# A change to a kernel

A Trainium2 kernel in Tile. Each change is traced through the code before it is run; then its result is given, and at the end why.

## The inputs

From the reference program:

~~~python
D_MODEL = 2048
BATCH = 1
SEQ = 512
DEPTH = 1
GRID_W = 64
CTX_LEN = 256
RWKV_WIDTH = 1024
RWKV_HEAD = 64
RWKV_HEADS = RWKV_WIDTH // RWKV_HEAD
LORA = 64
GN_EPS = 64e-5
ATT_WIDTH = D_MODEL - RWKV_WIDTH
HEAD_DIM = 64
N_HEADS = ATT_WIDTH // HEAD_DIM
KV_HEADS = 4
GROUP = N_HEADS // KV_HEADS
KV_WIDTH = KV_HEADS * HEAD_DIM
WINDOW = 128
BLOCK = 128
ROPE_THETA = 10000.0
NORM_EPS = 1e-6
SHIFT_COLS = 3 * RWKV_WIDTH + 4 * LORA
IN_COLS = SHIFT_COLS + RWKV_WIDTH + ATT_WIDTH + 2 * KV_WIDTH + ATT_WIDTH
kernel_name = "hymba_rwkv7_swa_prefix_dit_block"
_first_inputs = setup_inputs
_narrow_inputs = setup_inputs
~~~

The reference program's inputs, by name, type and shape:

~~~text
x: float32 [1, 512, 2048]
c: float32 [1, 2048]
ctx: float32 [1, 256, 2048]
c_ctx: float32 [2048]
w_ada: float32 [1, 2048, 6144]
b_ada: float32 [1, 6144]
norm_g: float32 [1, 2048]
w_in: float32 [1, 2048, 6912]
mu_shift: float32 [1, 3328]
w0: float32 [1, 2, 1024]
w2: float32 [1, 2, 64, 1024]
a0: float32 [1, 2, 1024]
a2: float32 [1, 2, 64, 1024]
k_k: float32 [1, 1024]
k_a: float32 [1, 1024]
r_k: float32 [1, 16, 64]
ln_x_g: float32 [1, 1024]
ln_x_b: float32 [1, 1024]
q_norm_g: float32 [1, 64]
k_norm_g: float32 [1, 64]
sink: float32 [1, 16]
w_out: float32 [1, 2048, 2048]
~~~

## The kernel

This version passes the check below. Parts that the changes do not touch are left out, as marked.

~~~python
import math
from contextlib import ExitStack
import numpy as np
import concourse.bass as bass
import concourse.tile as tile
from concourse import mybir
from concourse._compat import with_exitstack
F32 = mybir.dt.float32
F32R = mybir.dt.float32r
I32 = mybir.dt.int32
BF16 = mybir.dt.bfloat16
AF = mybir.ActivationFunctionType
ALU = mybir.AluOpType
AX = mybir.AxisListType
PSUM = bass.MemoryType.PSUM
DRAM = bass.MemoryType.DRAM
D = 2048
L = 512
C = 256
T = L + C
KC = D // 128
KAPPA = math.exp(-0.5)
NEG = -1.0e30
def col_tiles():
    r0, k0, v0, lw0, la0, z0, q0, ak0, av0, za0 = 0, 1024, 2048, 3072, 3200, 3328, 4352, 5376, 5632, 5888
    ar = np.arange(128)
    t, lw = [], []
    for d in range(2):
        lw.append(("lwa", d, np.concatenate([lw0 + 64 * d + np.arange(64), la0 + 64 * d + np.arange(64)])))
    for p in range(8):
        t.append(("k", p, k0 + 128 * p + ar))
        t.append(("v", p, v0 + 128 * p + ar))
        if p == 0:
            t += lw
    for j in range(2):
        t.append(("ak", j, ak0 + 128 * j + ar))
        t.append(("av", j, av0 + 128 * j + ar))
    for p in range(8):
        t.append(("r", p, r0 + 128 * p + ar))
        t.append(("zr", p, z0 + 128 * p + ar))
    for p in range(8):
        t.append(("q", p, q0 + 128 * p + ar))
        t.append(("za", p, za0 + 128 * p + ar))
# ... lines 44 to 46 left out
NCTX = 22
NLOCK = 4
MU_KINDS = ("lwa", "k", "v", "r")
def constants():
    f = np.float32
    c = {}
    c["ident"] = np.eye(128, dtype=f)
    bo = np.zeros((128, 128), f)
    bo[:64, :64] = 1
    bo[64:, 64:] = 1
    c["bones"] = bo
    s = np.arange(64)[:, None]
    t = np.arange(64)[None, :]
    m = np.zeros((128, 2, 2, 64), f)
    for d in range(2):
        for h in range(2):
            m[64 * h:64 * h + 64, d, 0] = (s < t) if d == 0 else (s > t)
            m[64 * h:64 * h + 64, d, 1] = (s <= t) if d == 0 else (s >= t)
    c["mar"] = m.reshape(128, 256)
# ... lines 66 to 84 stand in the diff
    c = {}
    rot = np.zeros((128, 128), f)
    for h in range(8):
        for i in range(16):
            if h % 2 == 0:
                rot[16 * (h + 1) + i, 16 * h + i] = -1
            else:
                rot[16 * (h - 1) + i, 16 * h + i] = 1
    c["rot"] = rot
    rows = np.repeat(np.arange(L // 64), 64).astype(f)
    cols = np.tile(np.arange(64), L // 64).astype(f)
    inv = f(10000.0) ** (-np.arange(16, dtype=f) / f(16))
    ar, ac = rows[:, None] * inv, cols[:, None] * inv
    ang = np.concatenate([ar, ar, ac, ac], -1)
    c["cos"] = np.tile(np.cos(ang).T, (2, 1)).astype(f)
    c["sin"] = np.tile(np.sin(ang).T, (2, 1)).astype(f)
    i = np.arange(128)[:, None]
    j = np.arange(128)[None, :]
# ... lines 103 to 109 stand in the diff
    g = {k: np.asarray(v) for k, v in i.items()}
    o = {}
    x = np.concatenate([g["x"][0], g["ctx"][0]], 0)
    o["xh"] = x.reshape(6, 128, KC, 128).transpose(2, 1, 0, 3).reshape(KC, 128, T)
    o["cc"] = np.stack([g["c"][0], g["c_ctx"]], -1).reshape(KC, 128, 2).transpose(1, 0, 2)
    wa = g["w_ada"][0].reshape(KC, 128, 3, D)
    ss = wa[:, :, [1, 0]].reshape(4, 4, 128, 2, KC, 128)
    o["wss"] = ss.transpose(4, 0, 2, 1, 3, 5).reshape(KC, 4, 128, 4, 256)
    o["wga"] = wa[:, :, 2].reshape(8, 2, 128, 4, 512).transpose(3, 0, 2, 1, 4)
    ba = g["b_ada"][0].reshape(3, KC, 128)
    o["wt"] = np.stack([g["w_in"][0][:, c].reshape(KC, 128, 128).transpose(1, 0, 2) for _, _, c in COLS])
    mu = np.stack([g["mu_shift"][0][c] for k, _, c in COLS if k in MU_KINDS], 1)
    par = [mu, ba[1].T, ba[0].T, ba[2].T, g["norm_g"][0].reshape(KC, 128).T]
    for n in ("k_k", "k_a", "r_k", "ln_x_g", "ln_x_b"):
        par.append(g[n][0].reshape(8, 128).T)
    for n in ("a0", "w0"):
        par.append(g[n][0].reshape(2, 8, 128).transpose(2, 1, 0).reshape(128, 16))
    par.append(np.tile(g["q_norm_g"][0], 2)[:, None])
    par.append(np.tile(g["k_norm_g"][0], 2)[:, None])
    par.append(np.broadcast_to(g["sink"][0], (128, 16)))
    o["par"] = np.concatenate(par, 1)
    wz = np.stack([g["w2"][0], g["a2"][0]], 1).reshape(2, 2, 64, 8, 128)
# ... lines 132 to 134 left out
    o["kon"] = np.concatenate([c[n] for n in CONST_NAMES], 1)
    c = attention_constants()
    o["kat"] = np.concatenate([c[n] for n in ATT_NAMES], 1)
    return {k: np.ascontiguousarray(v) for k, v in o.items()}
PAR = {}
_o = 0
for _n, _w in (("mu", 26), ("bsc", 16), ("bsh", 16), ("bga", 16), ("g", 16), ("k_k", 8), ("k_a", 8), ("r_k", 8), ("ln_g", 8),
# ... lines 142 to 144 left out
NPAR = _o
class Body:
# ... lines 147 to 150 left out
    def pool(self, name, stack=None, **kw):
        kw.setdefault("bufs", 1)
        kw.setdefault("reuse_waits", "tile")
        return (stack or self.ctx).enter_context(self.tc.tile_pool(name=name, **kw))
    def t(self, pool, shape, tag, dt=F32, nm=None, **kw):
        self.n += 1
        return pool.tile(list(shape), dt, tag=tag, name=f"{nm or tag}_{self.n}", **kw)
    def run(self):
        nc = self.nc
        self.const_pool = self.pool("const", side="left")
        self.dram = self.pool("scr", space=DRAM, reuse_waits="pool")
# ... lines 162 to 164 left out
    def setup(self):
        nc, a = self.nc, self.a
        cp = self.const_pool
        self.kon = {}
        w = a["kon"].shape[1]
        kon = self.t(cp, (128, w), "kon")
        nc.sync.dma_start(out=kon, in_=a["kon"])
        o = 0
        c = constants()
        for n in CONST_NAMES:
            self.kon[n] = kon[:, o:o + c[n].shape[1]]
            o += c[n].shape[1]
        self.ident = self.kon["ident"]
        par = self.t(cp, (128, NPAR), "par")
        nc.sync.dma_start(out=par, in_=a["par"])
        self.par = {n: par[:, s:e] for n, (s, e) in PAR.items()}
        drv = self.t(cp, (128, 26 * 2 + 16 + 8 * 2 + 16 * 2), "drv")
        self.omm, self.hmu = drv[:, 0:26], drv[:, 26:52]
        self.b1, self.h1, self.h2, self.ha0 = drv[:, 52:68], drv[:, 68:76], drv[:, 76:84], drv[:, 84:100]
        self.hw0 = drv[:, 100:116]
        v = nc.vector
        v.tensor_scalar(self.omm, self.par["mu"], -1.0, 1.0, ALU.mult, ALU.add)
        v.tensor_scalar(self.hmu, self.par["mu"], 0.5, None, ALU.mult)
        v.tensor_scalar(self.b1, self.par["bsc"], 1.0, None, ALU.add)
        v.tensor_scalar(self.h1, self.par["k_a"], 0.5, None, ALU.mult)
# ... lines 190 to 197 stand in the diff
        self.dak = [self.t(d, (128, T), f"dak{p}") for p in range(2)]
        self.dav = [self.t(d, (128, T), f"dav{p}") for p in range(2)]
        self.dmix = [self.t(d, (128, L), f"dmix{p}") for p in range(16)]
        self.dlw = [self.t(d, (128, T), f"dlw{p}") for p in range(2)]
        self.dqf = [self.t(d, (128, L), f"dqf{p}") for p in range(8)]
        self.dkf = [self.t(d, (128, T), f"dkf{p}") for p in range(2)]
        self.dq, self.dr, self.dzr, self.dza = ([self.t(d, (128, L), f"d{n}{p}") for p in range(8)]
                                                for n in ("q", "r", "zr", "za"))
    def rsqrt(self, pool, x, n, bufs=1):
# ... lines 207 to 209 left out
        nc.vector.tensor_scalar(y.bitcast(I32), x.bitcast(I32), -0.5, float(0x5F3759DF), ALU.mult, ALU.add)
        for _ in range(3):
            nc.vector.tensor_tensor(w, y, y, ALU.mult)
            nc.vector.tensor_tensor(w, w, x, ALU.mult)
            nc.vector.tensor_scalar(w, w, -0.5, 1.5, ALU.mult, ALU.add)
            nc.vector.tensor_tensor(y, y, w, ALU.mult)
        return y
    def split(self, src, pool, n):
        nc = self.nc
        hi = self.t(pool, (128, n), "whi", F32R, bufs=self.nw)
        lo = self.t(pool, (128, n), "wlo", F32R, bufs=self.nw)
        nc.scalar.copy(hi, src)
        self.losub(lo, src, hi.bitcast(F32), ALU.subtract)
        return hi, lo
    def phase_a(self):
        nc, a = self.nc, self.a
        es = ExitStack()
        xlat = self.pool("xlat", es, side="right")
        keep = self.pool("keep", es, side="left")
        self.ctx_es = ExitStack()
        xctx = self.pool("xctx", self.ctx_es, side="right")
        self.xh, self.xl, self.ch, self.cl = [], [], [], []
        self.xlat, self.xctx = xlat, xctx
# ... lines 233 to 244 stand in the diff
        self.nunit, self.pipe, self.cnt = 0, [], {}
        e1 = ExitStack()
# ... lines 247 to 263 stand in the diff
        self.run_fill(16)
        self.pipeline(units, wk, pq, (NT - NCTX - 1) * 16)
        e1.close()
        es.close()
    def phase_b(self):
        nc, a = self.nc, self.a
        es = ExitStack()
        self.wpool, self.nw, self.nwf = self.pool("wso", es, side="left"), 2, 3
        mp = self.pool("mix", es, side="right")
        e1 = ExitStack()
        wk = self.pool("atw", e1, side="right")
        pq = self.pool("psT", e1, space=PSUM)
        self.npt = 2
        self.gcol = self.t(mp, (128, 16), "gcol")
        self.mixa = [self.t(mp, (128, L), f"ma{k}") for k in range(8)]
        part = [self.t(mp, (128, L), f"pa{j}") for j in range(KC)]
        mh, ml = [], []
        def halves(x, pool):
            hi, lo = self.t(pool, (128, L), f"mh{len(mh)}", F32R), self.t(pool, (128, L), f"ml{len(ml)}", F32R)
            nc.vector.tensor_copy(hi, x)
            nc.gpsimd.tensor_tensor(lo, x, hi.bitcast(F32), ALU.subtract)
            mh.append(hi)
            ml.append(lo)
        def mms(acc, hi, lo, kc, first, last):
            nc.tensor.matmul(acc, lhsT=hi, rhs=mh[kc], start=first, stop=False)
            nc.tensor.matmul(acc, lhsT=hi, rhs=ml[kc], start=False, stop=False)
            nc.tensor.matmul(acc, lhsT=lo, rhs=mh[kc], start=False, stop=last)
        for k in range(8):
            m = self.t(wk, (128, 1280), "apr", bufs=2)[:, :L]
            nc.scalar.dma_start(out=m, in_=self.dmix[k])
            halves(m, mp)
        self.fill = self.gemm(range(KC), range(2), a["wo"], lambda j: self.t(pq, (128, 512), "acc"), mms,
                              lambda j, acc: nc.scalar.copy(part[j], acc))
        gate = self.gate_cols(wk, pq)
        self.attend(wk, pq, gate, KC * 8)
# ... lines 299 to 301 left out
        e1.close()
        e1 = ExitStack()
        fk = self.pool("fin", e1, side="right")
        pq = self.pool("psO", e1, space=PSUM)
        for k in range(8):
            halves(self.mixa[k], fk)
        def end(j, acc):
            t = self.t(fk, (128, L), "ot", bufs=2)
            nc.vector.tensor_tensor(t, acc, part[j], ALU.add)
            o = self.t(fk, (128, L), "oo", bufs=2)
            nc.scalar.activation(o, t, AF.Identity, scale=self.gcol[:, j:j + 1])
            pending.append((j, o))
        def finish():
            j, o = pending.pop(0)
            xt = self.t(fk, (128, L), "xr", bufs=2)
            nc.scalar.dma_start(out=xt, in_=a["xh"][j][:, 0:L])
            pt = self.t(pq, (128, 512), "pt", bufs=2)
            for t in range(4):
                nc.tensor.transpose(pt[:, 128 * t:128 * t + 128], o[:, 128 * t:128 * t + 128], self.ident)
            y = self.t(fk, (128, L), "oy", bufs=2)
            nc.vector.tensor_tensor(y, pt, xt, ALU.add)
# ... lines 323 to 325 left out
        for i, _ in enumerate(self.gemm(range(KC), (2, 3), a["wo"], lambda j: self.t(pq, (128, 512), "acc", bufs=2),
# ... lines 327 to 330 left out
        e1.close()
        es.close()
    def lockstep(self):
        nc, a = self.nc, self.a
        es = ExitStack()
        lp = self.lp = self.pool("lock", es, side="left")
        pp = self.pool("psL", es, space=PSUM)
# ... lines 338 to 348 left out
        ident = self.ident
# ... lines 350 to 352 left out
        for kc in range(KC):
# ... lines 354 to 356 left out
            for y, t0, nt in x:
                sl = slice(128 * t0, 128 * (t0 + nt))
# ... lines 359 to 365 left out
        ada, s2, xt, wts = {}, {}, {}, {}
# ... lines 367 to 404 left out
        def turn(kc, i):
            if kc >= KC:
                return
            y, t0, nt = xk[kc][i]
            yv = y.rearrange("p (t c) -> p t c", t=nt)
            nc.vector.tensor_tensor(yv, yv, rstd[:, t0:t0 + nt].unsqueeze(2).to_broadcast([128, nt, 128]), ALU.mult)
            pt = self.t(pp, (128, 512), "pt")[:, :128 * nt]
            for t in range(nt):
                nc.tensor.transpose(pt[:, 128 * t:128 * t + 128], y[:, 128 * t:128 * t + 128], ident)
            xt = self.t(lp, (128, L), "xt", bufs=3)[:, :128 * nt]
# ... lines 415 to 418 left out
            nc.gpsimd.tensor_tensor(lo[kc], xt, hi[kc].bitcast(F32), ALU.subtract)
# ... lines 420 to 426 left out
        for kc in range(KC):
            whi, wlo = wts.pop(kc)
            for j in range(NLOCK):
                self.mms(accl[j], accc[j], whi[:, 128 * j:128 * j + 128], wlo[:, 128 * j:128 * j + 128], kc,
# ... lines 431 to 440 left out
        es.close()
    def mms(self, pl, pc, hi, lo, kc, cstart=None):
        nc = self.nc
        st, sp = kc == 0, kc == KC - 1
        cst = st if cstart is None else cstart
        nc.tensor.matmul(pl, lhsT=hi, rhs=self.xh[kc], start=st, stop=False)
# ... lines 447 to 454 left out
    def gemm(self, tiles, hs, w, begin, mms, end):
# ... lines 456 to 470 left out
        for i, (j, h) in enumerate(groups):
# ... lines 472 to 476 left out
            for k in range(4):
                last = h == hs[-1] and k == 3
                mms(acc, hi[:, 128 * k:128 * k + 128], lo[:, 128 * k:128 * k + 128], 4 * h + k,
                    h == hs[0] and k == 0, last)
                if last:
                    end(j, acc)
                yield
    def project(self, js, ps):
        def begin(j):
            return (self.t(ps, (128, 512), "pl", bufs=2),
                    self.t(ps, (128, 256), "pc", bufs=2) if j < NCTX else None)
        def end(j, acc):
            self.evac(j, *acc)
            self.done.add(COLS[j][:2])
        return self.gemm(js, range(4), self.a["wt"], begin,
                         lambda acc, hi, lo, kc, first, last: self.mms(*acc, hi, lo, kc), end)
    def run_fill(self, n):
        for _ in range(n):
            next(self.fill, None)
    def evac(self, j, pl, pc):
        nc = self.nc
# ... lines 498 to 504 stand in the diff
            for p, s, n in segs:
                nc.scalar.activation(o[:, s:s + n], p, AF.Identity, scale=om)
                nc.vector.scalar_tensor_tensor(o[:, s + 1:s + n], p[:, 0:n - 1], hm, o[:, s + 1:s + n], ALU.mult,
                                               ALU.add)
                nc.vector.scalar_tensor_tensor(o[:, s:s + n - 1], p[:, 1:n], hm, o[:, s:s + n - 1], ALU.mult,
                                               ALU.add)
        else:
            for p, s, n in segs:
                nc.scalar.copy(o[:, s:s + n], p)
        if kind == "lwa":
            nc.scalar.activation(o[0:64, :], o[0:64, :], AF.Tanh)
            nc.sync.dma_start(out=self.dlw[i], in_=o)
            for m in range(2):
# ... lines 518 to 526 stand in the diff
        n = T if pc is not None else L
# ... lines 528 to 543 stand in the diff
        ntt = n // 128
        gen = lambda nm: self.t(wk, (128, 512), "g", bufs=self.ngen, nm=nm)
# ... lines 546 to 559 stand in the diff
        s.whi = self.t(wk, (128, 512), "wzh", F32R)
        s.wlo = self.t(wk, (128, 512), "wzl", F32R)
        nc.scalar.copy(s.whi, w)
        nc.gpsimd.tensor_tensor(s.wlo, w, s.whi.bitcast(F32), ALU.subtract)
        yield
        kkp = self.par["k_k"][:, p:p + 1]
        sq = gen("sq")[:, :n]
        nc.scalar.activation(sq, s.k, AF.Square, scale=kkp)
        pn = self.t(ps, (128, 512), "pt", bufs=self.npt, nm="pn")
# ... lines 569 to 578 left out
        pk = self.t(ps, (128, 512), "pt", bufs=self.npt, nm="pinv")
        for t in range(ntt):
            ix = self.t(wk, (128, 128), "invx", bufs=2)
            nc.scalar.copy(ix.rearrange("p (h c) -> p h c", h=2),
                                  inv[:, 2 * t:2 * t + 2].unsqueeze(2).to_broadcast([128, 2, 64]))
            nc.tensor.transpose(pk[:, 128 * t:128 * t + 128], ix, self.ident)
        nc.vector.scalar_tensor_tensor(s.kk, s.k, kkp, pk[:, :n], ALU.mult, ALU.mult)
        yield
    def pipeline(self, units, wk, ps, nfill):
        n = len(units)
        pr = None
        st = {}
        left = nfill
        for i in range(n + 2):
            def seq():
                nonlocal pr
                if 0 <= i - 2:
                    u = st.pop(i - 2)
                    yield from self.levels(u, wk, ps)
                    yield from self.scan(u, wk, ps)
                    if u.seg == 2:
                        yield from self.rwkv_out(u.p, u.pr, wk, ps)
                if i < n:
                    p, seg = units[i]
                    if seg < 2:
                        pr = type("Pair", (), {})()
                        yield from self.pair(pr, p, wk, ps, seg > 0)
                    st[i] = type("Unit", (), {})()
                    yield from self.prep(st[i], p, pr, seg, wk, ps)
            par = self.solve(st[i - 1], wk, ps) if 0 < i <= n else iter(())
            if i < n:
                p, seg = units[i]
                need = {("r", p)} if seg else {("k", p), ("v", p)}
                while not need <= self.done:
                    self.run_fill(1)
                    left -= 1
            m = left // (n + 2 - i)
            left -= m
            self.weave(seq(), par, m, (units[0][1], i >= 2, i < n, units[min(i, n - 1)][1]))
# ... lines 618 to 624 stand in the diff
                self.run_fill(1)
                f += 1
            while q < npar and q * total < c * npar * 1.6:
                next(par, None)
                q += 1
        self.cnt[key] = max(c, 1)
        while f < nfill or q < npar:
# ... lines 632 to 634 left out
            for _ in range(2):
                next(par, None)
                q += 1
        for _ in par:
            pass
    def prep(self, s, p, pr, seg, wk, ps):
        nc = self.nc
        s.p, s.pr, s.seg = p, pr, seg
        lat = seg > 0
        nf = 2 if lat else 1
        n = 256
        s.t0 = {0: (0, 0), 1: (0, 256), 2: (256, 0)}[seg]
        tmp = lambda tag, shape=(128, n), **kw: self.t(wk, shape, tag, **kw)
# ... lines 648 to 665 stand in the diff
                yield
            sg, a = th
            nc.gpsimd.tensor_scalar(sg, sg, 0.5, 0.5, ALU.mult, ALU.add)
            nc.vector.tensor_tensor_scan(sg, self.kon["rm"], sg, 0.0, ALU.mult, ALU.add)
            en, ez = tmp("en", (128, 4, 65), bufs=self.ntm), tmp("ez", (128, 4, 65), bufs=self.ntm)
            for x, sc in ((en, -KAPPA), (ez, KAPPA)):
                nc.gpsimd.memset(x[:, :, 0:1], 1.0)
# ... lines 673 to 679 left out
            k, kk = pr.k[:, o], pr.kk[:, o]
            hk = tmp("hk", bufs=self.ntm)
            nc.scalar.activation(hk, a, AF.Identity, scale=self.h1[:, p:p + 1], bias=self.h2[:, p:p + 1])
            kd = pr.kds[:, o] if seg == 1 else hk
            nc.vector.tensor_tensor(kd, hk, k, ALU.mult)
            nc.gpsimd.tensor_tensor(bk[:, d, :, 1 - d, :], ch(kd), ip, ALU.mult)
            if seg == 2:
                nc.gpsimd.tensor_tensor(pr.kds[:, o], pr.kds[:, o], kd, ALU.add)
            nc.vector.scalar_tensor_tensor(a, a, 1.0, kk, ALU.add, ALU.mult)
            nc.vector.scalar_tensor_tensor(bk[:, d, :, d, :], ch(a), -0.5, ip, ALU.mult, ALU.mult)
            nc.vector.tensor_tensor(kr[:, d, :, 0, :], ch(kk), pex, ALU.mult)
# ... lines 691 to 698 stand in the diff
            pb_ = pt("pab")
# ... lines 700 to 706 stand in the diff
                pa = pt("pa")
                pav = pa.rearrange("p (c d f t) -> p c d f t", c=cpb, d=2, f=nf)
                for c in range(c0, c0 + cpb):
                    for d in range(2):
                        nc.tensor.matmul(pav[:, c - c0, d], lhsT=bk[H[e], d, c], rhs=kr[H[e], d, c], start=True,
                                         stop=True)
                m = mar if lat else mar[:, :, 0:1, :]
                nc.vector.tensor_tensor(s.ar[:, e, c0:c0 + cpb].rearrange("p c d f t -> p c (d f) t"),
                                        pav.rearrange("p c d f t -> p c (d f) t"),
                                        m.rearrange("p d f t -> p (d f) t").unsqueeze(1).to_broadcast(
                                            [128, cpb, 2 * nf, 64]), ALU.mult)
                yield
        self.relay_out(s)
        s.kb = tmp("kb", (128, 2, 2, 4, 64), bufs=self.nper)
        for e in range(2):
            pk = pt("pkb")
            for d in range(2):
                for c in range(4):
                    o = 64 * (4 * d + c)
                    nc.tensor.transpose(pk[:, o:o + 64], bk[H[e], d, c], self.ident[H[e], H[e]])
            nc.scalar.copy(s.kb[:, :, e], pk.rearrange("p (d c t) -> p d c t", d=2, c=4))
            yield
        s.uv = tmp("uv", (128, 4, 2, 2, 64), bufs=self.nper)
        for d in range(2):
            pv = pt("pv")
            for c in range(4):
                t = s.t0[d] + 64 * c
                if d == 0:
                    nc.tensor.transpose(pv[:, 128 * c:128 * c + 128], pr.v[:, t:t + 128], self.ident)
                else:
# ... lines 737 to 784 stand in the diff
        R = [slice(32 * i, 32 * i + 32) for i in range(4)]
# ... lines 786 to 818 stand in the diff
                                    self.kon["i64"][H[d], 128:160].unsqueeze(1).to_broadcast([64, 8, 32]), ALU.add)
        yield
# ... lines 821 to 827 stand in the diff
    def scan(self, s, wk, ps):
        nc = self.nc
        p, pr, seg = s.p, s.pr, s.seg
        lat = seg > 0
        if seg == 1:
            pr.py = self.t(ps, (128, 512), "py", bufs=1)
            nc.tensor.matmul(pr.py, lhsT=self.zb[:, 0:128], rhs=self.zb, start=True, stop=False, skip_group_check=True)
        if lat:
            pyv = pr.py.rearrange("p (t w) -> p t w", t=4)
# ... lines 837 to 843 stand in the diff
            sc = (None if i == 0 else s.pc[:, 0, i - 1:i], s.pc[:, 1, cs[1]:cs[1] + 1])
            pu = pu_("pu")
            for e in range(2):
                for d in range(2):
                    nc.tensor.matmul(pu[H[d], 64 * e:64 * e + 64], lhsT=s.ar[H[1 - d], e, cs[d], d, 0, :],
                                     rhs=s.uv[H[1 - d], cs[d], d, e, :], start=e == 0, stop=st is None and e == 1,
                                     skip_group_check=True, tile_position=(64 * (1 - d), 64 * d))
            mb = None
            if st is not None:
                mb = self.t(wk, (128, 2, 2, 64), "mb", bufs=2)
                for d in range(2):
                    src = st[:, d].unsqueeze(1).to_broadcast([128, 2, 64])
                    if sc[d] is None:
                        nc.vector.tensor_tensor(mb[:, d], src, bm, ALU.mult)
                    else:
                        nc.vector.scalar_tensor_tensor(mb[:, d], src, sc[d], bm, ALU.mult, ALU.mult)
                for d in range(2):
                    nc.tensor.matmul(pu[H[d]], lhsT=s.kr[:, d, cs[d], 0, :], rhs=mb[:, d], start=False, stop=True,
                                     skip_group_check=True, tile_position=(0, 64 * d))
            ur = self.t(wk, (128, 128), "ur", bufs=2)
            nc.vector.tensor_copy(ur, pu)
            yield
            pw = pu_("pw")
            for e in range(2):
                for d in range(2):
                    es = slice(64 * e, 64 * e + 64)
                    nc.tensor.matmul(pw[H[d], es], lhsT=s.q[H[d], e, cs[d], :], rhs=ur[H[d], es], start=True,
                                     stop=True, tile_position=(64 * d, 64 * d))
            pwv = pw.rearrange("p (e v) -> p e v", e=2)
            nc.vector.tensor_copy(s.uv[H[0], cs[0], 0], pwv[H[0]])
            nc.scalar.copy(s.uv[H[1], cs[1], 1], pwv[H[1]])
            yield
            if not (seg == 2 and last):
                pd = pu_("pd").rearrange("p (d v) -> p d v", d=2)
                for d in range(2):
                    for e in range(2):
                        nc.tensor.matmul(pd[H[e], d], lhsT=s.kb[:, d, e, cs[d], :], rhs=s.uv[:, cs[d], d, e, :],
                                         start=True, stop=True, tile_position=(0, 64 * e))
            if lat:
                for d in range(2):
                    c = cs[d] + s.t0[d] // 64
                    nc.tensor.matmul(pyv[H[c % 2], c // 2], lhsT=s.kr[:, d, cs[d], 1, :], rhs=mb[:, d], start=False,
                                     stop=False, skip_group_check=True, tile_position=(0, 64 * (c % 2)))
                for e in range(2):
                    for d in range(2):
                        c = cs[d] + s.t0[d] // 64
                        nc.tensor.matmul(pyv[H[c % 2], c // 2, 64 * e:64 * e + 64], lhsT=s.ar[:, e, cs[d], d, 1, :],
                                         rhs=s.uv[:, cs[d], d, e, :], start=False,
                                         stop=seg == 2 and last and e == 1 and d == 1, skip_group_check=True,
# ... lines 893 to 899 stand in the diff
                for d in range(2):
                    nc.vector.scalar_tensor_tensor(s2[:, d], st[:, d], 1.0 if sc[d] is None else sc[d], pd[:, d],
# ... lines 902 to 919 stand in the diff
        mu = self.t(wk, (128, 8), "gmu")
        nc.vector.tensor_reduce(mu, g(py), AX.X, ALU.add)
        nc.vector.tensor_scalar(mu, mu, 1.0 / 64, None, ALU.mult)
        yc = gen("yc")
        nc.vector.tensor_tensor(g(yc), g(py), bc(mu), ALU.subtract)
        sq = gen("gsq")
        nc.scalar.activation(sq, yc, AF.Square)
        var = self.t(wk, (128, 8), "gvar")
        nc.vector.tensor_reduce(var, g(sq), AX.X, ALU.add)
        nc.vector.tensor_scalar(var, var, 1.0 / 64, 64e-5, ALU.mult, ALU.add)
        yield
        rs = self.rsqrt(wk, var, 8)
        yield
        nc.gpsimd.tensor_tensor(g(yc), g(yc), bc(rs), ALU.mult)
        for _ in range(4):
            yield
        pt = self.t(ps, (128, 512), "pu", bufs=self.npu, nm="pyt")
        for t in range(4):
# ... lines 938 to 944 stand in the diff
        nc = self.nc
        nc.sync.dma_start(out=z, in_=dz)
        nc.scalar.activation(th, z, AF.Tanh, scale=0.5)
        nc.vector.scalar_tensor_tensor(th, th, 1.0, z, ALU.add, ALU.mult)
        nc.vector.scalar_tensor_tensor(o, o, 0.5, th, ALU.mult, ALU.mult)
    def head_norm(self, x, n, gain, out, wk, ps):
        nc = self.nc
# ... lines 952 to 955 left out
        pn = self.t(ps, (128, 512), "pt", bufs=self.npt)
# ... lines 957 to 960 left out
        nc.vector.tensor_scalar(ms, pn[:, 0:2 * ntt], 1.0 / 64, 1e-6, ALU.mult, ALU.add)
# ... lines 962 to 964 left out
        for t0 in range(0, ntt, 4):
            nt = min(4, ntt - t0)
            ix = self.t(wk, (128, 4, 128), "invx")[:, :nt]
            nc.gpsimd.tensor_copy(ix.rearrange("p t (h c) -> p (t h) c", h=2),
                                  inv[:, 2 * t0:2 * (t0 + nt)].unsqueeze(2).to_broadcast([128, 2 * nt, 64]))
            yield
            pk = self.t(ps, (128, 512), "pt", bufs=self.npt)
            for t in range(nt):
                nc.tensor.transpose(pk[:, 128 * t:128 * t + 128], ix[:, t], self.ident)
            sl = slice(128 * t0, 128 * (t0 + nt))
            nc.vector.scalar_tensor_tensor(out[:, sl], x[:, sl], gain, pk[:, :128 * nt], ALU.mult, ALU.mult)
        yield
    def rope(self, x, wk, ps):
        nc = self.nc
        pr = self.t(ps, (128, 512), "pt", bufs=self.npt)
        nc.tensor.matmul(pr, lhsT=self.kat["rot"], rhs=x, start=True, stop=True)
        t = self.t(wk, (128, L), "rot")
        nc.vector.tensor_tensor(t, pr, self.kat["sin"], ALU.mult)
        nc.gpsimd.tensor_tensor(x, x, self.kat["cos"], ALU.mult)
        nc.gpsimd.tensor_tensor(x, x, t, ALU.add)
        yield
    def attention_setup(self, wk, ps):
# ... lines 987 to 995 left out
        nc.vector.tensor_copy(self.idb, self.ident)
# ... lines 997 to 1000 left out
        nc.vector.tensor_scalar(self.qg, self.par["qg"], 0.125, None, ALU.mult)
        self.nsink = self.t(wk, (128, 16), "nsink")
        nc.vector.tensor_scalar(self.nsink, self.par["sink"], -1.0, None, ALU.mult)
        self.vt = self.t(wk, (128, 6, 4, 64), "vt")
        self.khi, self.klo = [None] * 4, [None] * 4
        for j in range(2):
            x = self.t(wk, (128, 1280), "apt", bufs=2)[:, :T]
            nc.sync.dma_start(out=x, in_=self.dak[j])
            kn = self.t(wk, (128, 1280), "apr", bufs=2)[:, :T]
            yield from self.head_norm(x, T, self.par["kg"], kn, wk, ps)
            yield from self.rope(kn[:, 0:L], wk, ps)
            nc.sync.dma_start(out=self.dkf[j], in_=kn)
            for e in range(2):
                k2 = self.t(wk, (128, 1280), "apt", bufs=2)[:, :T]
                for i in range(2):
                    nc.sync.dma_start(out=k2[64 * i:64 * i + 64], in_=self.dkf[j][64 * e:64 * e + 64])
                hi = self.t(wk, (128, T), f"khi{j}{e}", F32R)
                lo = self.t(wk, (128, T), f"klo{j}{e}", F32R)
                nc.scalar.copy(hi, k2)
                nc.gpsimd.tensor_tensor(lo, k2, hi.bitcast(F32), ALU.subtract)
# ... lines 1021 to 1052 left out
    def attend(self, wk, ps, gate, nfill):
        self.qs = {}
        left, nf = nfill, 0
# ... lines 1056 to 1078 left out
    def attention(self, wk, ps):
        nc = self.nc
        todo = None
        for hp in range(8):
# ... lines 1083 to 1091 left out
            for b in range(4):
# ... lines 1093 to 1095 left out
                for e in range(2):
                    lhs = qs[:, e, 128 * b:128 * b + 128]
                    banks = set()
                    def mm(o0, w, rhs, lhs=lhs, stop=False):
                        bank = (640 * e + o0) // 512
# ... lines 1101 to 1114 left out
                pr = self.t(wk, (128, 1280), "apr", bufs=2).rearrange("p (e k) -> p e k", e=2)
# ... lines 1116 to 1123 left out
    def values(self, h, b, pr, kts, wk, ps):
        nc = self.nc
        nk = len(kts)
        pt = self.t(wk, (128, 1280), "apt", bufs=2).rearrange("p (m q) -> p m q", q=128)
# ... lines 1128 to 1151 left out
        on = self.t(wk, (128, 4, 2, 64), "ao")
# ... lines 1153 to 1209 left out
~~~

## The check

Each version is built for the chip and then run in the instruction-level simulator with its race detector on. The run must end, and the outputs must be finite and agree with the reference within bounds. A version can fail by a data race, a semaphore race, a deadlock, NaN or inf, wrong values, a read of memory that it has not written, or a refusal by the build. The simulator fills memory that was never written with NaN and refuses most reads of bytes that still belong to an earlier tile. Tile gives a tile its slot at its first write; tiles of one tag take their slots in the order in which the code first writes them, while other ready work may be reordered; a deadlock over slots is found when the kernel is built.

## Change 1, to the kernel above

~~~diff
--- before.py
+++ after.py
@@ -66,19 +66,16 @@
     rm = np.ones((128, 256), f)
     rm[:, ::64] = 0
     c["rm"] = rm
-    i16 = np.zeros((128, 32), f)
     i64 = np.zeros((128, 160), f)
     for p in range(128):
         first = p < 64
-        if (p % 32 < 16) == first:
-            i16[p, p % 32] = 1
         a = (p % 64 < 32) == first
         if a:
             i64[p, p % 64] = 1
             i64[p, 128 + p % 32] = 1
         else:
             i64[p, 64 + p % 64] = 1
-    c["i16"], c["i64"] = i16, i64
+    c["i64"] = i64
     return c
 def attention_constants():
     f = np.float32
@@ -103,7 +100,7 @@
     c["mprev"] = np.where(j >= i, 0, NEG).astype(f)
     c["mnext"] = np.where(j <= i, 0, NEG).astype(f)
     return c
-CONST_NAMES = ("ident", "bones", "mar", "rm", "i16", "i64")
+CONST_NAMES = ("ident", "bones", "mar", "rm", "i64")
 ATT_NAMES = ("rot", "cos", "sin", "mprev", "mnext")
 def layout(i):
     f = np.float32
@@ -190,8 +187,6 @@
         v.tensor_scalar(self.h2, self.par["k_a"], -0.5, 1.0, ALU.mult, ALU.add)
         v.tensor_scalar(self.ha0, self.par["a0"], 0.5, None, ALU.mult)
         v.tensor_scalar(self.hw0, self.par["w0"], 0.5, None, ALU.mult)
-        self.i32 = self.t(cp, (128, 32), "i32")
-        v.tensor_reduce(self.i32, self.ident.rearrange("p (b r) -> p r b", b=4), AX.X, ALU.add)
         d = self.dram
         self.dk = [self.t(d, (128, T), f"dk{p}") for p in range(8)]
         self.dv = [self.t(d, (128, T), f"dv{p}") for p in range(8)]
@@ -233,12 +228,14 @@
         for kc in range(KC):
             self.xh.append(self.t(xlat, (128, L), f"xh{kc}", F32R))
             self.ch.append(self.t(xctx, (128, C), f"ch{kc}", F32R))
-        self.lws = [[self.t(keep, (128, T), f"lws{d}{i}", F32R) for i in range(2)] for d in range(2)]
+        self.lws = [[(self.t(keep, (128, L), f"lwl{d}{i}", F32R), self.t(xctx, (128, C), f"lwc{d}{i}", F32R))
+                     for i in range(2)] for d in range(2)]
         self.wpool, self.nw, self.nwf = self.pool("wst", es, side="left"), 2, 3
-        self.stage, self.nsh = self.pool("stage", es, side="left"), 2
+        es2 = ExitStack()
+        self.stage, self.nsh = self.pool("stage", es2, side="left"), 2
         self.lockstep()
         self.done = {("k", 0), ("v", 0)}
-        self.mf = [self.t(keep, (128, 2, 64), f"mf{p}") for p in range(8)]
+        self.dmf = [self.t(self.dram, (128, 2, 64), f"dmf{p}") for p in range(8)]
         self.sel2 = self.kon["bones"].rearrange("p (h c) -> p h c", h=2)[:, :, 0]
         self.zb = self.t(self.const_pool, (1, 512), "zb", BF16)
         nc.vector.memset(self.zb, 0.0)
@@ -247,17 +244,19 @@
         ps = self.pool("psA", e1, space=PSUM)
         wk = self.pool("cwk", self.ctx_es, side="right")
         pq = self.pool("psB", e1, space=PSUM)
-        self.npt, self.npu, self.nper, self.ngen, self.ntm = 2, 2, 2, 1, 1
+        self.npt, self.npu, self.nper, self.nar, self.ngen, self.ntm = 2, 2, 2, 2, 1, 1
         self.qmats(wk, self.nper)
         self.fill = self.project(range(NLOCK, NCTX), ps)
         self.pipeline([(p, 0) for p in range(8)], wk, pq, (NCTX - NLOCK) * 16)
         e1.close()
         self.ctx_es.close()
+        es2.close()
+        self.stage = self.pool("stage2", es, side="left")
         e1 = ExitStack()
         wk = self.pool("lwk", e1, side="right")
         ps = self.pool("psA2", e1, space=PSUM)
         pq = self.pool("psB2", e1, space=PSUM)
-        self.npt, self.npu, self.nper, self.ngen, self.ntm = 3, 2, 2, 3, 1
+        self.npt, self.npu, self.nper, self.nar, self.ngen, self.ntm = 3, 2, 2, 3, 2, 1
         self.qmats(wk, self.nper)
         self.fill = self.project(range(NCTX, NT), ps)
         units = [(p, seg) for p in range(8) for seg in (1, 2)]
@@ -498,7 +497,7 @@
         kind, i, _ = COLS[j]
         segs = [(pl, 0, L)] + ([(pc, L, C)] if pc is not None else [])
         o = (self.t(self.lp, (128, T), "lo", bufs=2) if kind == "lwa" else
-             self.t(self.stage, (128, T), "sh", bufs=self.nsh))
+             self.t(self.stage, (128, T if j < NCTX else L), "sh", bufs=self.nsh))
         if kind in MU_KINDS:
             m = sum(1 for k, _, _ in COLS[:j] if k in MU_KINDS)
             om, hm = self.omm[:, m:m + 1], self.hmu[:, m:m + 1]
@@ -518,9 +517,9 @@
                 w = self.t(self.lp, (128, T), "lw", bufs=4)
                 for h in range(2):
                     nc.sync.dma_start(out=w[64 * h:64 * h + 64], in_=self.dlw[i][64 * m:64 * m + 64])
-                st = self.lws[i][m]
-                nc.scalar.copy(st, w)
-                nc.vector.tensor_tensor(st[64:128], w[64:128], st[64:128].bitcast(F32), ALU.subtract)
+                for st, sl in zip(self.lws[i][m], (slice(0, L), slice(L, T))):
+                    nc.scalar.copy(st, w[:, sl])
+                    nc.vector.tensor_tensor(st[64:128], w[64:128, sl], st[64:128].bitcast(F32), ALU.subtract)
             return
         dst = {"k": self.dk, "v": self.dv, "ak": self.dak, "av": self.dav, "q": self.dq, "r": self.dr,
                "zr": self.dzr, "za": self.dza}[kind][i]
@@ -528,16 +527,15 @@
         nc.scalar.dma_start(out=dst, in_=o[:, :n])
     def qmats(self, pool, n):
         nc = self.nc
+        i64 = self.kon["i64"]
+        fix = lambda x, o: nc.gpsimd.tensor_copy(x, i64[:, o:o + 64].unsqueeze(1).to_broadcast([128, 8, 64]))
         self.lev = []
         for i in range(n):
-            h, r = self.t(pool, (128, 8, 32), f"lh{i}"), self.t(pool, (128, 8, 32), f"lr{i}")
-            nc.gpsimd.memset(h, 0.0)
-            nc.gpsimd.tensor_copy(r, self.kon["i16"].unsqueeze(1).to_broadcast([128, 8, 32]))
+            h, r = self.t(pool, (128, 8, 32), f"lh{i}"), self.t(pool, (128, 8, 64), f"lr{i}")
+            fix(r, 0)
             self.lev.append((h, r))
-        self.r64, self.z64 = self.t(pool, (128, 8, 64), "r64"), self.t(pool, (128, 8, 64), "z64")
-        i64 = self.kon["i64"]
-        for x, d0, d1 in ((self.r64, i64[:, 0:64], i64[:, 0:64]), (self.z64, i64[:, 64:128], i64[:, 64:128])):
-            nc.gpsimd.tensor_copy(x, d0.unsqueeze(1).to_broadcast([128, 8, 64]))
+        self.z64 = self.t(pool, (128, 8, 64), "z64")
+        fix(self.z64, 64)
     def pair(self, s, p, wk, ps, lat):
         nc = self.nc
         n, off = (L, 0) if lat else (C, L)
@@ -546,14 +544,16 @@
         s.lat, s.n, s.off = lat, n, off
         s.k = self.t(wk, (128, n), "k")
         nc.sync.dma_start(out=s.k, in_=self.dk[p][:, off:off + n])
-        s.v = self.t(wk, (128, n + 64), "v", bufs=2 if lat else 1)
+        s.v = self.t(wk, (128, n + 64), "v")
         nc.gpsimd.memset(s.v[:, 0:64], 0.0)
         nc.sync.dma_start(out=s.v[:, 64:64 + n], in_=self.dv[p][:, off:off + n])
         if lat:
-            s.r = self.t(wk, (128, n), "r", bufs=2)
+            s.r = self.t(wk, (128, n), "r")
             nc.sync.dma_start(out=s.r, in_=self.dr[p])
-            s.kds = self.t(wk, (128, n), "kds", bufs=2)
+            s.kds = self.t(wk, (128, n), "kds")
             s.py = None
+            s.mf = self.t(wk, (128, 2, 64), "mf", bufs=2)
+            nc.sync.dma_start(out=s.mf, in_=self.dmf[p])
         w = gen("wz")
         for h in range(2):
             nc.sync.dma_start(out=w[64 * h:64 * h + 64], in_=self.a["wz"][p])
@@ -618,7 +618,7 @@
     def weave(self, seq, par, nfill, key):
         total = self.cnt.get(key, 40)
         c = f = q = 0
-        npar = 17
+        npar = 33
         for _ in seq:
             c += 1
             while f < nfill and f * total < c * nfill:
@@ -648,18 +648,17 @@
         pt = lambda nm: self.t(ps, (128, 512), "pt", bufs=self.npt, nm=nm)
         ch = lambda x: x.rearrange("p (c t) -> p c t", t=64)
         H = (slice(0, 64), slice(64, 128))
-        kr = s.kr = tmp("kr", (128, 2, 4, nf, 64), bufs=self.nper)
+        kr = s.kr = tmp("kr", (128, 2, 4, nf, 64), bufs=self.nar)
         bk = tmp("bk", (128, 2, 4, 2, 64))
         s.pc = tmp("pc", (128, 2, 4), bufs=4)
         for d in range(2):
             o = slice(s.t0[d], s.t0[d] + n)
-            oo = slice(pr.off + s.t0[d], pr.off + s.t0[d] + n)
             th = []
             for m, bias in ((0, self.hw0), (1, self.ha0)):
                 pz = pt("pz")[:, :n]
                 i = 128 * (2 * d + m)
-                nc.tensor.matmul(pz, lhsT=pr.whi[:, i:i + 128], rhs=self.lws[d][m][:, oo], start=True, stop=False)
-                nc.tensor.matmul(pz, lhsT=pr.wlo[:, i:i + 128], rhs=self.lws[d][m][:, oo], start=False, stop=True)
+                nc.tensor.matmul(pz, lhsT=pr.whi[:, i:i + 128], rhs=self.lws[d][m][1 - lat][:, o], start=True, stop=False)
+                nc.tensor.matmul(pz, lhsT=pr.wlo[:, i:i + 128], rhs=self.lws[d][m][1 - lat][:, o], start=False, stop=True)
                 t = tmp(f"th{m}", bufs=self.ntm)
                 nc.scalar.activation(t, pz, AF.Tanh, scale=0.5, bias=bias[:, 2 * p + d:2 * p + d + 1])
                 th.append(t)
@@ -691,8 +690,8 @@
             if lat:
                 nc.gpsimd.tensor_tensor(kr[:, d, :, 1, :], ch(pr.r[:, o]), pin, ALU.mult)
             yield
-        s.ar = tmp("ar", (128, 2, 4, 2, nf, 64), bufs=self.nper)
-        s.ad = tmp("ad", (128, 8, 64))
+        s.ar = tmp("ar", (128, 2, 4, 2, nf, 64), bufs=self.nar)
+        s.ad = tmp("ad", (128, 8, 32))
         cpb = 512 // (2 * nf * 64)
         mar = self.kon["mar"].rearrange("p (d f t) -> p d f t", d=2, f=2)
         for e in range(2):
@@ -700,7 +699,10 @@
             for c in range(4):
                 nc.tensor.matmul(pb_[H[1], 64 * c:64 * c + 64], lhsT=kr[H[e], 1, c, 0, :], rhs=bk[H[e], 1, c, 1, :],
                                  start=True, stop=True, tile_position=(64 * e, 64))
-            nc.scalar.copy(s.ad[H[1], 4 * e:4 * e + 4], pb_[H[1], :n].rearrange("p (c t) -> p c t", t=64))
+            for q in range(2):
+                r = slice(64 + 32 * q, 96 + 32 * q)
+                nc.scalar.copy(s.ad[r, 4 * e:4 * e + 4],
+                               pb_[r, :n].rearrange("p (c t) -> p c t", t=64)[:, :, 32 * q:32 * q + 32])
         yield
         for c0 in range(0, 4, cpb):
             for e in range(2):
@@ -737,48 +739,54 @@
                     nc.tensor.transpose(pv[H[0], 128 * c:128 * c + 128], pr.v[:, t + 64:t + 128], self.ident)
             nc.scalar.copy(s.uv[H[1 - d], :, d], pv[H[1 - d]].rearrange("p (c e t) -> p c e t", c=4, e=2))
             yield
+        if seg == 2:
+            rr = self.t(wk, (128, 512), "g", bufs=self.ngen, nm="rr")
+            nc.vector.scalar_tensor_tensor(rr, pr.r, self.par["r_k"][:, p:p + 1], pr.kds, ALU.mult, ALU.mult)
+            pb_ = pt("pbon")
+            nc.tensor.matmul(pb_, lhsT=self.kon["bones"], rhs=rr, start=True, stop=True)
+            pr.bv = self.t(wk, (128, 512), "bv", bufs=2)
+            nc.vector.tensor_tensor(pr.bv, pb_, pr.v[:, 64:64 + L], ALU.mult)
+            yield
     def relay_out(self, s):
         nc = self.nc
         self.n += 1
-        s.it, s.iy = (self.t(self.dram, (2, 2, 2, 8, 16, 16), f"{x}{self.n}") for x in ("it", "iy"))
+        s.it, s.iy = (self.t(self.dram, (2, 2, 8, 32, 32), f"{x}{self.n}") for x in ("it", "iy"))
         for d in range(2):
             for q in range(2):
-                for h in range(2):
-                    o = 32 * q + 16 * h
-                    if d == 0:
-                        src = s.ar[o:o + 16, :, :, 0, 0, o:o + 16].rearrange("s e c t -> s (e c) t")
-                    else:
-                        src = s.ad[64 + o:80 + o, :, o:o + 16]
-                    nc.sync.dma_start(out=s.it[h, d, q].rearrange("m s t -> s m t"), in_=src)
+                o = slice(32 * q, 32 * q + 32)
+                if d == 0:
+                    src = s.ar[o, :, :, 0, 0, o].rearrange("s e c t -> s (e c) t")
+                else:
+                    src = s.ad[64 + 32 * q:96 + 32 * q]
+                nc.sync.dma_start(out=s.it[q, d].rearrange("m s t -> s m t"), in_=src)
     def solve(self, s, wk, ps):
         nc, v = self.nc, self.nc.vector
-        flat = lambda y: y.rearrange("h d q m s t -> (h d q m) s t")
+        flat = lambda y: y.rearrange("q d m s t -> (q d m) s t")
         s.lh, s.lr = self.lev[self.nunit % len(self.lev)]
         self.nunit += 1
-        ai = self.t(wk, (64, 16, 16), "ai")
+        ai = self.t(wk, (32, 32, 32), "xt", nm="ai")
         nc.sync.dma_start(out=ai, in_=flat(s.it))
-        x = self.t(wk, (64, 16, 16), "xi")
-        tm = self.t(wk, (64, 64), "xtmp")
+        x = self.t(wk, (32, 32, 32), "xi")
+        tm = self.t(wk, (32, 256), "xtmp")
         nc.gpsimd.memset(x, 0.0)
-        nc.gpsimd.memset(x.rearrange("p a b -> p (a b)")[:, 0::17], 1.0)
-        yield
-        for i in range(15):
-            m, w = 15 - i, i + 1
+        nc.gpsimd.memset(x.rearrange("p a b -> p (a b)")[:, 0::33], 1.0)
+        yield
+        for i in range(31):
+            m, w = 31 - i, i + 1
             tv = tm[:, :m * w].rearrange("p (a b) -> p a b", a=m)
-            v.tensor_tensor(tv, ai[:, i, i + 1:16].unsqueeze(2).to_broadcast([64, m, w]),
-                            x[:, i, 0:w].unsqueeze(1).to_broadcast([64, m, w]), ALU.mult)
-            v.tensor_tensor(x[:, i + 1:16, 0:w], x[:, i + 1:16, 0:w], tv, ALU.add)
-            yield
-        xt = self.t(wk, (64, 16, 16), "xu")
-        v.tensor_copy(xt[32:64], x[32:64].rearrange("p a b -> p b a"))
-        nc.sync.dma_start(out=flat(s.iy)[0:32], in_=x[0:32])
-        nc.sync.dma_start(out=flat(s.iy)[32:64], in_=xt[32:64])
+            v.tensor_tensor(tv, ai[:, i, i + 1:32].unsqueeze(2).to_broadcast([32, m, w]),
+                            x[:, i, 0:w].unsqueeze(1).to_broadcast([32, m, w]), ALU.mult)
+            v.tensor_tensor(x[:, i + 1:32, 0:w], x[:, i + 1:32, 0:w], tv, ALU.add)
+            yield
+        xt = self.t(wk, (32, 32, 32), "xt")
+        nc.scalar.copy(xt, x.rearrange("p a b -> p b a"))
+        nc.sync.dma_start(out=flat(s.iy)[0:16], in_=x[0:16])
+        nc.sync.dma_start(out=flat(s.iy)[16:32], in_=xt[16:32])
         for d in range(2):
             for q in range(2):
-                for h in range(2):
-                    o = 64 * d + 32 * q + 16 * h
-                    nc.sync.dma_start(out=(s.lh if h == d else s.lr)[o:o + 16, :, 16 * h:16 * h + 16],
-                                      in_=s.iy[h, d, q].rearrange("m s t -> s m t"))
+                r = slice(64 * d + 32 * q, 64 * d + 32 * q + 32)
+                dst = s.lh[r] if q == d else s.lr[r, :, 32 * q:32 * q + 32]
+                nc.sync.dma_start(out=dst, in_=s.iy[q, d].rearrange("m s t -> s m t"))
         yield
     def levels(self, s, wk, ps):
         nc = self.nc
@@ -786,33 +794,13 @@
         H = (slice(0, 64), slice(64, 128))
         bank = lambda nm, w: self.t(ps, (128, 512), "pu", bufs=self.npu, nm=nm)[:, :8 * w].rearrange(
             "p (m t) -> p m t", m=8)
-        z = self.t(wk, (128, 8, 32), "zz")
-        qd = self.t(wk, (128, 8, 32), "qd")
         q_ = s.q = self.t(wk, (128, 2, 4, 64), "qq")
-        pz = bank("plz", 32)
-        for m in range(8):
-            e, c = m // 4, m % 4
-            for i in range(4):
-                nc.tensor.matmul(pz[R[i], m], lhsT=s.ar[R[i], e, c, i // 2, 0, R[i % 2]], rhs=s.lh[R[i], m],
-                                 start=True, stop=True, tile_position=(32 * i, 32 * i))
-        nc.vector.tensor_tensor(z, pz, self.i32.unsqueeze(1).to_broadcast([128, 8, 32]), ALU.add)
-        yield
-        pq = bank("plq", 32)
-        for m in range(8):
-            for i in range(4):
-                l, r = (s.lr, z) if i in (0, 3) else (z, s.lr)
-                nc.tensor.matmul(pq[R[i], m], lhsT=l[R[i], m], rhs=r[R[i], m], start=True, stop=True,
-                                 tile_position=(32 * i, 32 * i))
-        nc.vector.tensor_copy(qd, pq)
-        nc.scalar.copy(self.r64[R[1], :, 32:64], pq[R[1]])
-        nc.scalar.copy(self.r64[R[2], :, 0:32], pq[R[2]])
-        yield
         pz = bank("plz", 32)
         for m in range(8):
             e, c = m // 4, m % 4
             for d in range(2):
                 k = R[3 * d]
-                nc.tensor.matmul(pz[H[d], m], lhsT=s.ar[k, e, c, d, 0, :], rhs=qd[k, m], start=True, stop=True,
+                nc.tensor.matmul(pz[H[d], m], lhsT=s.ar[k, e, c, d, 0, :], rhs=s.lh[k, m], start=True, stop=True,
                                  tile_position=(96 * d, 64 * d))
         for d in range(2):
             nc.vector.tensor_tensor(self.z64[H[d], :, R[d]], pz[H[d]],
@@ -821,7 +809,7 @@
         pq = bank("plq", 64)
         for m in range(8):
             for d in range(2):
-                nc.tensor.matmul(pq[H[d], m], lhsT=self.z64[H[d], m], rhs=self.r64[H[d], m], start=True, stop=True,
+                nc.tensor.matmul(pq[H[d], m], lhsT=self.z64[H[d], m], rhs=s.lr[H[d], m], start=True, stop=True,
                                  tile_position=(64 * d, 64 * d))
         nc.scalar.copy(q_.rearrange("p e c t -> p (e c) t"), pq)
         yield
@@ -837,7 +825,7 @@
         H = (slice(0, 64), slice(64, 128))
         pu_ = lambda nm: self.t(ps, (128, 512), "pu", bufs=self.npu, nm=nm)[:, :128]
         bm = self.sel2.unsqueeze(2).to_broadcast([128, 2, 64])
-        st = self.mf[p] if lat else None
+        st = pr.mid if seg == 2 else pr.mf if lat else None
         for i in range(4):
             cs = (i, 3 - i)
             last = i == 3
@@ -893,7 +881,10 @@
                                          tile_position=(0, 64 * (c % 2)))
                 if seg == 2 and last:
                     break
-            s2 = self.mf[p] if last else self.t(wk, (128, 2, 64), "sm", bufs=2)
+            if last and seg == 1:
+                s2 = pr.mid = self.t(wk, (128, 2, 64), "smid")
+            else:
+                s2 = self.t(wk, (128, 2, 64), "sm", bufs=2)
             if st is None:
                 nc.vector.tensor_copy(s2, pd)
             else:
@@ -902,18 +893,13 @@
                                                    ALU.mult, ALU.add)
             if last:
                 nc.vector.tensor_scalar(s2[:, 0], s2[:, 0], s.pc[:, 0, 3:4], None, ALU.mult)
+                if not lat:
+                    nc.sync.dma_start(out=self.dmf[p], in_=s2)
             st = s2
             yield
     def rwkv_out(self, p, s, wk, ps):
         nc = self.nc
         gen = lambda nm: self.t(wk, (128, 512), "g", bufs=self.ngen, nm=nm)
-        rr = gen("rr")
-        nc.vector.scalar_tensor_tensor(rr, s.r, self.par["r_k"][:, p:p + 1], s.kds, ALU.mult, ALU.mult)
-        pb_ = self.t(ps, (128, 512), "pu", bufs=self.npu, nm="pbon")
-        nc.tensor.matmul(pb_, lhsT=self.kon["bones"], rhs=rr, start=True, stop=True)
-        bv = gen("bv")
-        nc.vector.tensor_tensor(bv, pb_, s.v[:, 64:64 + L], ALU.mult)
-        yield
         g = lambda x: x.rearrange("p (g v) -> p g v", g=8)
         bc = lambda x: x.unsqueeze(2).to_broadcast([128, 8, 64])
         py = s.py
@@ -938,7 +924,7 @@
             nc.tensor.transpose(pt[:, 128 * t:128 * t + 128], yc[:, 128 * t:128 * t + 128], self.ident)
         o = gen("go")
         nc.scalar.activation(o, pt, AF.Identity, scale=self.par["ln_g"][:, p:p + 1], bias=self.par["ln_b"][:, p:p + 1])
-        nc.gpsimd.tensor_tensor(o, o, bv, ALU.add)
+        nc.gpsimd.tensor_tensor(o, o, s.bv, ALU.add)
         self.gate(o, self.dzr[p], gen("gz"), gen("gth"))
         nc.scalar.dma_start(out=self.dmix[p], in_=o)
     def gate(self, o, dz, z, th):
~~~

### Trace

1. The diff in order.
- `constants`: "i16" goes and `kon` shrinks by 32 columns.
- `setup`: `self.i32` goes.
- `phase_a`: `lws` becomes pairs of L and C tiles in `keep` and `xctx`. `stage` moves to `es2`, with a "stage2" pool later. `mf` becomes the DRAM list `dmf`. `nar` is added. The latent stage sets `3, 2, 2, 3, 2, 1`.
- `evac`: "sh" width depends on j, and the `lws` fill is split.
- `qmats`: `lr` is 64 wide; `r64` goes.
- `pair`: "v", "r", "kds" drop to one slot, and "mf" (two slots) is loaded from `dmf`.
- `weave`: `npar` is 33.
- `prep`: `kr` and `ar` use `nar`, `ad` is 32 wide, and `rr` and `bv` are formed here.
- `relay_out`, `solve`, `levels`: 32-blocks replace 16-blocks.
- `scan`: `pr.mid` and `dmf`.
- `rwkv_out`: `rr` and `bv` are gone; `s.bv` is read.

2. Constants. `CONST_NAMES` drops "i16", and both the host layout and `setup` walk that tuple, so offsets agree. The users of `i16`, `i32` and `r64` in the diff are removed with them. No printed line still names them.

3. `lws`. Do the two halves match their readers? The tuple is (L part, C part). `prep` reads `[1 - lat]`: with `lat` True this is index 0, with False index 1. The slice `o` starts at `s.t0[d]`, that is 0 or 256 for latent (within 512) and 0 for context (within 256). Both parts are filled by `zip(self.lws[i][m], (slice(0, L), slice(L, T)))` before the pipeline starts. The context parts live in `xctx`, closed with `ctx_es` after the context pipeline, and later units read only index 0. This holds.

4. Stage pools. "wst" opens on the left before "stage"; the lock pool opens and closes above "stage". `es2.close()` then pops "stage" as the topmost left pool, and "stage2" goes in its place. In the latent phase j >= NCTX gives "sh" width L, and n there is L because `pc` is None. The context phase keeps T.

5. `solve` indices. `it` is (q, d, m, s, t), so `flat` gives 2*2*8 = 32 rows of 32x32. The diagonal `[:, 0::33]` gives 32 ones. Trip i=0: m=31, w=1, `tv` has 31 elements. Trip i=15: m=16, w=16, 256 elements, which is the maximum and fits `xtmp` (32, 256). Trip i=30: m=1, w=31. The first yield, 31 loop yields and the last one make 33, matching `npar = 33`. "xt" serves `ai` and then `xt` in one slot: `ai` is last read at i=30 and `xt` is first written afterwards by `nc.scalar.copy`, so that slot is free in time.

6. Where the inverses land. Rows 0..15 of `flat` are q=0 and come from `x`; rows 16..31 are q=1 and come from the transpose. For d=0, q=0 goes to `s.lh[0:32]` and q=1 to `s.lr[32:64, :, 32:64]`. For d=1, q=1 goes to `s.lh[96:128]` and q=0 to `s.lr[64:96, :, 0:32]`. `levels` reads `s.lh[k, m]` with k = R[0] and R[3], both written. `lr` columns not written by DMA hold `fix(r, 0)`: rows 0..31 and 96..127 have their identity, other rows zero outside the replaced block. No byte is read unwritten.

7. `ad`. Rows 64..95 take columns 0:32 of each 64 and rows 96..127 take 32:64. `relay_out` reads `s.ad[64 + 32 * q:96 + 32 * q]`, the same diagonal blocks. Both ScalarE copies start at partitions 64 and 96 and read PSUM, which that engine may.

8. Single slots for "v", "r", "kds". At trip i = 2p+2 `seq` scans unit 2p, then runs `pair` for p+1. Does anything of pair p still need them? The seg 2 `prep` of p ran at trip 2p+1 and formed `rr` and `pr.bv` there; `scan` reads only `s.kr`, `s.ar`, `s.uv`, `s.kb`, `s.q` and the state. `rwkv_out` at 2p+3 reads `s.bv`, and the next "bv" is formed after it, in the same trip. The slots free up.

9. State. Context units write `dmf[p]` after the last `tensor_scalar` on `s2[:, 0]`; `pair` in the latent stage loads it. `pr.mid` is written at the end of seg 1 and read in seg 2; the next "smid" is written one pair later. `seg == 2 and last` breaks before touching a new state. Sound.

10. Tag "g" in the latent stage. The assignment `self.npt, self.npu, self.nper, self.nar, self.ngen, self.ntm = 3, 2, 2, 3, 2, 1` puts `ngen` at 2, where it was 3. Are more than two "g" tiles ever live? In `rwkv_out`: `yc` takes one slot and `gsq` the other. After the `tensor_reduce` of `g(sq)`, `gsq` is done. `o = gen("go")` is first written by the Identity activation, into the slot of `gsq`. Then `self.gate(o, self.dzr[p], gen("gz"), gen("gth"))`.

11. Inside `gate`. `nc.sync.dma_start(out=z, in_=dz)` is the first write of `gz`; the transposes have read `yc`, so `gz` takes that slot. Next `nc.scalar.activation(th, z, AF.Tanh, scale=0.5)` is the first write of `gth`. The two slots hold `go` and `gz`. `gz` is read by this very activation and again by `scalar_tensor_tensor(th, th, 1.0, z, ...)`, which needs `th`. `go` is read by `scalar_tensor_tensor(o, o, 0.5, th, ...)` and by the store to `dmix`, both after `th`. So `gth` needs a release that waits on `gth` itself.

12. Could another order escape? Tiles of one tag are first written in code order, so `go`, `gz`, `gth` cannot swap. Moving `bv` to its own tag does not help, since the three are live together without it. With three slots the old code fitted exactly: `bv` had its last read in the add before `gate` finished, leaving `go`, `gz`, `gth`. The cycle arises for p=0 already, at seg 2.

13. Other places. In the context stage `ngen` is 1, but `rwkv_out` runs only for `u.seg == 2`, so no gate there; `pair` used one slot before too. `rr` in `prep` is read by one matmul and is short-lived. For space, `ar` and `kr` add 12 KiB and the solve tiles about 6 KiB, against removals of similar size in `keep`, `stage`, "v", "r", "kds" and "g"; the total cannot be formed from the printed lines.

14. Weighing. The shortage of "g" slots is certain on every schedule: three tiles of one tag must coexist in two slots in the first `rwkv_out`. A space refusal is only possible. The rest of the rework closes. The forecast is a deadlock over slots, found when the kernel is built.

Verdict before the run: it deadlocks (chance of passing: 3 in 100).

### Result

The version deadlocked.

~~~text
DeadlockException: Deadlock detected!
Tile v_1776_9438 (needed by I-9439, InstMemset from kernel.py::548) is waiting for a slot of tag 'v' of pool 'lwk' (bufs=1); all of that tag's slots are held by v_1566_8309.
Tile r_1777_9441 (needed by I-9442, InstDMACopy from kernel.py::552) is waiting for a slot of tag 'r' of pool 'lwk' (bufs=1); all of that tag's slots are held by r_1567_8312.
Tile ez_1817_9614 (needed by I-9617, InstMemset from kernel.py::671) is waiting for a slot of tag 'ez' of pool 'lwk' (bufs=1); all of that tag's slots are held by ez_1808_9565.
Tile en_1816_9613 (needed by I-9615, InstMemset from kernel.py::671) is waiting for a slot of tag 'en' of pool 'lwk' (bufs=1); all of that tag's slots are held by en_1807_9564.
Tile k_1981_10558 (needed by I-10559, InstDMACopy from kernel.py::546) is waiting for a slot of tag 'k' of pool 'lwk' (bufs=1); all of that tag's slots are held by k_1775_9436.
Tile gth_1683_8930 (needed by I-8932, InstActivation from kernel.py::933) is waiting for a slot of tag 'g' of pool 'lwk' (bufs=2); all of that tag's slots are held by go_1681_8926, gz_1682_8929.
Tile mf_2196_11701 (needed by I-11702, InstDMACopy from kernel.py::556) is waiting for a slot of tag 'mf' of pool 'lwk' (bufs=2); all of that tag's slots are held by mf_1779_9444, mf_1985_10566.
Tile py_1950_10353 (needed by I-10354, InstMatmult from kernel.py::822) is waiting for a slot of tag 'py' of pool 'psB2' (bufs=1); all of that tag's slots are held by py_1742_9227.
Tile xi_1947_10324 (needed by I-10326, InstMemset from kernel.py::771) is waiting for a slot of tag 'xi' of pool 'lwk' (bufs=1); all of that tag's slots are held by xi_1846_9767.
If the tiles on a line above must be live at the same time, raise bufs= for their tag or give some of them another tag.
  line 1192, in kernel: with _tile.TileContext(nc) as tc:
~~~

## Trying a fix

Steps 10 to 12 found it: gth_1683_8930 waits while go_1681_8926 and gz_1682_8929 fill tag "g" of 'lwk' (bufs=2). One repair is to supply a third slot. Tag "bv" already owns an idle one of equal size, so `ngen` can stay 2.

~~~diff
--- before.py
+++ after.py
@@ -926,5 +926,5 @@
         nc.scalar.activation(o, pt, AF.Identity, scale=self.par["ln_g"][:, p:p + 1], bias=self.par["ln_b"][:, p:p + 1])
         nc.gpsimd.tensor_tensor(o, o, s.bv, ALU.add)
-        self.gate(o, self.dzr[p], gen("gz"), gen("gth"))
+        self.gate(o, self.dzr[p], gen("gz"), self.t(wk, (128, 512), "bv", bufs=2, nm="gth"))
         nc.scalar.dma_start(out=self.dmix[p], in_=o)
     def gate(self, o, dz, z, th):
~~~

At trip 2p+3 only `bv` of pair p is live under its tag. `gth` takes the other slot, and the next `bv`, first written later in that trip, takes the released one. Tag "g" then holds just `go` and `gz`, so `rr` follows and frees "v" and "r". No byte is added. The remaining risk is a fault in the left-out lines or a pool total that was never reached; it looks small. Chance of passing: 87 in 100.

The patched version passed the check.

The run confirms the borrowed "bv" slot and that no hidden fault or space refusal follows; the patched version was not run on a chip. The patch cures the fault and adds no bytes. Forming `rr` ends the reads of "r"; "v" comes free only with the product that follows it and forms `pr.bv`. It gives up an overlap: the next pair's `bv`, which had an idle second slot, now waits until the add has read `s.bv`.

## Why change 1 failed

A tile keeps its slot until its last access, read or write, is done. The rule comes from the message's holder lines and the code: the holders cannot be released before the waiting tile is written, since their last readers need it. Before the change `ngen` was 3 in the latent phase; the slot of the old `bv` came free at the add, and `gate` had its third slot.

On a chip. The build stops while the instructions are being ordered, so no program exists and nothing reaches a chip.

The trace in hindsight. The trace's forecast was right, and by the true cause. Steps 10 and 11 decided it. The tile numbers agree with step 12's p=0: `v_1566` precedes `gth_1683` and `v_1776` follows it, as pairs 1 and 2 around the first `rwkv_out`.

One step is false. Step 8 says `scan` "reads only `s.kr`, `s.ar`, `s.uv`, `s.kb`, `s.q` and the state"; it also reads `s.pc`, `self.zb` and `self.sel2`, and its matmuls accumulate into `pr.py`. The conclusion on "v", "r" and "kds" stands.

Step 3's claim that `lws` is filled before the pipeline leans on left-out lines of `lockstep`. The patched version leaves the size and slot count of every tag unchanged and passed the build, which settles the open space doubt of step 13.

To carry over. When a change lowers `bufs` for a tag shared by several short-lived tiles, list for each first write which earlier tiles of that tag still have a reader or writer that is that write itself or must wait for it, directly or through other tiles and slots. These must be fewer than `bufs`. Follow the tiles into helpers such as `gate`; a reader that stands later in the code but does not depend on the new tile can still run and free its slot.
